# A change to a kernel

A Trainium2 kernel in Tile. Each change is traced through the code before it is run; then its result is given, and at the end why.

## The inputs

From the reference program:

~~~python
D_MODEL = 1024
BATCH = 1
SEQ = 1024
DEPTH = 1
DEC_BATCH = 8
DEC_SEQ = 4
PAST_LEN = 8192
PAGE_SIZE = 128
LRU_BW = 128
D_RNN = (4 * D_MODEL // 3) // LRU_BW * LRU_BW
LRU_BLOCKS = D_RNN // LRU_BW
CONV_W = 4
LRU_C = 8.0
GLA_HEADS = 4
GLA_DK_TOTAL = D_MODEL // 2
GLA_DV_TOTAL = D_MODEL
GLA_DK = GLA_DK_TOTAL // GLA_HEADS
GLA_DV = GLA_DV_TOTAL // GLA_HEADS
GLA_RANK = 16
GLA_TAU = 16.0
GLA_CHUNK = 16
D_FF = ((8 * D_MODEL // 3 + 255) // 256) * 256
EPS = 1e-6
IN_SIZES = (D_RNN, D_RNN, GLA_DK_TOTAL, GLA_DK_TOTAL, GLA_DV_TOTAL, GLA_DV_TOTAL, GLA_RANK, D_MODEL, D_MODEL)
N_IN = sum(IN_SIZES)
kernel_name = "hybrid_rglru_gla_adaln_decode_step"
_drawn_inputs = setup_inputs
def setup_inputs(seed: int = 0) -> dict:
    key = jax.random.key(seed)
    ks = jax.random.split(key, 32)
    nrm = jax.random.normal
    D = D_MODEL
    u = jax.random.uniform(ks[20], (DEPTH, D_RNN), minval=0.9, maxval=0.999)
    s = u ** (1.0 / LRU_C)
    lru_lambda = jnp.log(s) - jnp.log1p(-s)
    return {
        "x_prompt": nrm(ks[0], (BATCH, SEQ, D)),
        "x_sample": nrm(ks[1], (DEC_BATCH, DEC_SEQ, D)),
        "c_prompt": nrm(ks[2], (BATCH, D)),
        "c_sample": nrm(ks[3], (DEC_BATCH, D)),
        "state_conv": nrm(ks[4], (DEPTH, DEC_BATCH, CONV_W - 1, D_RNN)) * 0.5,
        "state_lru": nrm(ks[5], (DEPTH, DEC_BATCH, D_RNN)) * 0.5,
        "state_gla": nrm(ks[6], (DEPTH, DEC_BATCH, GLA_HEADS, GLA_DK, GLA_DV)) * 0.3,
        "norm1_g": 1.0 + 0.05 * nrm(ks[7], (DEPTH, D)),
        "norm2_g": 1.0 + 0.05 * nrm(ks[8], (DEPTH, D)),
        "ada_w": nrm(ks[9], (DEPTH, D, 6 * D)) * (0.3 * D ** -0.5),
        "ada_b": 0.05 * nrm(ks[10], (DEPTH, 6 * D)),
        "w_in": nrm(ks[11], (DEPTH, D, N_IN)) * D ** -0.5,
        "conv_w": nrm(ks[12], (DEPTH, CONV_W, D_RNN)) * CONV_W ** -0.5,
        "conv_b": 0.02 * nrm(ks[13], (DEPTH, D_RNN)),
        "lru_wa": nrm(ks[14], (DEPTH, LRU_BLOCKS, LRU_BW, LRU_BW)) * LRU_BW ** -0.5,
        "lru_ba": 0.02 * nrm(ks[15], (DEPTH, D_RNN)),
        "lru_wx": nrm(ks[16], (DEPTH, LRU_BLOCKS, LRU_BW, LRU_BW)) * LRU_BW ** -0.5,
        "lru_bx": 0.02 * nrm(ks[17], (DEPTH, D_RNN)),
        "lru_lambda": lru_lambda,
        "gla_wa2": nrm(ks[18], (DEPTH, GLA_RANK, GLA_DK_TOTAL)) * GLA_RANK ** -0.5,
        "gla_ba": 1.0 + 0.1 * nrm(ks[19], (DEPTH, GLA_DK_TOTAL)),
        "gla_norm_g": 1.0 + 0.05 * nrm(ks[21], (DEPTH, GLA_DV_TOTAL)),
        "proj_a": nrm(ks[22], (DEPTH, D_RNN, D)) * D_RNN ** -0.5,
        "proj_b": nrm(ks[23], (DEPTH, GLA_DV_TOTAL, D)) * GLA_DV_TOTAL ** -0.5,
        "w_out": nrm(ks[24], (DEPTH, D, D)) * D ** -0.5,
        "ffn_w1": nrm(ks[25], (DEPTH, D, 2 * D_FF)) * D ** -0.5,
        "ffn_w2": nrm(ks[26], (DEPTH, D_FF, D)) * D_FF ** -0.5,
        "final_g": 1.0 + 0.05 * nrm(ks[27], (D,)),
    }
def setup_inputs(seed=0):
    import zlib
    import numpy as np
    out = dict(_drawn_inputs(seed))
    spreads = {}
    factors = {'norm2_g': 6.706, 'lru_ba': 8.0, 'lru_bx': 7.561, 'gla_norm_g': 8.0}
    for name, (base, spread) in spreads.items():
        noise = np.random.default_rng([zlib.crc32(name.encode()), seed]).standard_normal(out[name].shape)
        drawn = base * np.exp(spread * noise) if base else spread * noise
        out[name] = __import__('jax').numpy.asarray(drawn.astype(out[name].dtype))
    for name, factor in factors.items():
        out[name] = (out[name] * factor).astype(out[name].dtype)
    return out
~~~

## The kernel

This version passes the check below. Parts that the changes do not touch are left out, as marked.

~~~python
from contextlib import ExitStack
import concourse.bass as bass
import concourse.tile as tile
from concourse import mybir
from concourse._compat import with_exitstack
F32 = mybir.dt.float32
F32R = mybir.dt.float32r
I32 = mybir.dt.int32
AF = mybir.ActivationFunctionType
OP = mybir.AluOpType
AX = mybir.AxisListType
PSUM = bass.MemoryType.PSUM
P = 128
D = 1024
KD = 8
NR = 10
NH = 4
NF = 22
NB = 8
TS = 4
HP = 512
NS = NB * TS
WID = (HP, HP + NS)
CHUNKS = ([(0, HP)], [(0, 272), (272, 272)])
LEVELS = (64, 32, 16, 8, 4, 2, 1)
EPS = 1e-6
EARLY = 4
AHEAD = 70
GSPLIT = (6, 5)
V_N1, V_N2, V_ADAB, V_CW, V_CB = 0, 8, 16, 64, 104
V_BA, V_BX, V_LAM, V_GBA, V_GN, V_FG = 114, 124, 134, 144, 148, 156
V_TOT = 164
T_UX, T_UG, T_Q, T_K, T_V, T_R, T_GA, T_GB = 0, 10, 20, 24, 28, 36, 44, 52
def bc(ap, shape):
    return ap.to_broadcast(shape)
def at(t, off, *dims):
    one = t[:, off:off + 1]
    return bass.AP(one.tensor, one.offset, [list(one.ap[0])] + [list(d) for d in dims])
@with_exitstack
def hybrid_layer(ctx, tc, I, O):
    nc = tc.nc
    pe, act, dve, pool, sp = nc.tensor, nc.scalar, nc.vector, nc.gpsimd, nc.sync
    def traced():
        return nc.cur_bb.bb.instructions
    def as_written(begin, engines):
        order = mybir.DependencyInfo(mybir.DependencyClass.NoSync, mybir.DependencyReason.DATA)
        for e in engines:
            mine = [i for i in list(traced())[begin:] if i.engine == e]
            for a, b in zip(mine, mine[1:]):
                tc.add_manual_dep(b, a.name, order, reason="as written")
    cp = ctx.enter_context(tc.tile_pool(name="cp", bufs=1))
    wp = ctx.enter_context(tc.tile_pool(name="wp", bufs=3))
    hp = ctx.enter_context(tc.tile_pool(name="hp", bufs=8))
    sbig = ctx.enter_context(tc.tile_pool(name="sbig", bufs=17))
    xp = ctx.enter_context(tc.tile_pool(name="xp", bufs=8))
    tp = ctx.enter_context(tc.tile_pool(name="tp", bufs=6))
    axp = ctx.enter_context(tc.tile_pool(name="axp", bufs=2, space=PSUM))
    def S(name, dt=F32):
        return sbig.tile([P, 2 * 544], dt, tag="S", name=name)
    def T(name, w=544):
        return tp.tile([P, w], F32, tag="t", name=name)
    def ACC(name):
        return tp.tile([P, 544], F32, tag="acc", name="acc" + name, bufs=2)
    mmp = ExitStack()
    mmk = [0, None]
    def mm_pool(banks):
        mmp.close()
        mmk[:] = banks, mmp.enter_context(tc.tile_pool(name=f"mm{banks}", bufs=6 // banks, space=PSUM))
    def mm(name):
        return mmk[1].tile([P, mmk[0], 512], F32, tag="mm", name=name)
    def ax(name):
        return axp.tile([P, 512], F32, tag="ax", name=name)
    ct = cp.tile([P, KD, 9], F32, name="ct")
    sp.dma_start(ct, I["cT"])
    vec = cp.tile([P, V_TOT], F32, name="vec")
    sp.dma_start(vec, I["vec"])
    ident = cp.tile([P, P], F32, name="ident")
    pool.dma_start(ident, I["ident"])
    lmask = cp.tile([P, 5, P], F32, name="lmask")
    bmask = cp.tile([P, NB], F32, name="bmask")
    hlru0 = cp.tile([P, NR, NB], F32, name="hlru0")
    sconv = cp.tile([P, NR, NB, 3], F32, name="sconv")
    def load_later():
        for t, src in (lmask, "lmask"), (bmask, "bmask"), (hlru0, "slru"), (sconv, "sconv"):
            sp.dma_start(t, I[src])
    wa2 = cp.tile([P, NH, P], F32R, name="wa2")
    ones = cp.tile([P, 1], F32, name="ones")
    pool.memset(ones, 1.0)
    eps = cp.tile([P, 1], F32, name="eps")
    pool.memset(eps, EPS)
    root = cp.tile([P, 1], F32, name="root")
    nvec = cp.tile([P, 2 * KD], F32, name="nvec")
    dve.tensor_scalar_mul(nvec, vec[:, V_N1:V_N1 + 2 * KD], -0.5 / D)
    fgw = cp.tile([P, KD], F32, name="fgw")
    rmask = cp.tile([P, 576], F32, name="rmask")
# ... lines 96 to 98 left out
    hist = cp.tile([P, NR, 3], F32, name="hist")
    pool.memset(hist, 0.0)
    hlast = cp.tile([P, NR], F32, name="hlast")
    sfin = cp.tile([P, NH, 256], F32, name="sfin")
    tails = cp.tile([P, NR, 36], F32, name="tails")
    mod = cp.tile([P, 48, 9], F32, name="mod")
    gains = cp.tile([P, 4, KD, 9], F32, name="gains")
    shd = cp.tile([P, 2, KD, NB], F32, name="shd")
    def load_raw(src, n, name):
        raw = wp.tile([P, 1024], F32, tag="raw", name=name + "_raw")
        sp.dma_start(raw[:, :n], src)
        return raw
    def load_w(src, n, name):
        return split_w(load_raw(src, n, name), n, name)
    def split_w(raw, n, name):
        hl = wp.tile([P, 2, 1024], F32R, tag="hl", name=name + "_hl", bufs=3)
        with tc.high_priority(AHEAD):
            act.activation(hl[:, 0, :n], raw[:, :n], AF.Copy)
            dve.tensor_sub(hl[:, 1, :n], raw[:, :n], hl[:, 0, :n].bitcast(F32))
        return hl
    held = {}
    def load_kept(key, src, n, name, last):
        if key in held:
            return held.pop(key)
        hl = load_w(src, n, name)
        if last:
            held[key] = hl
        return hl
    def split_apart(raw, n, name):
        hi, lo = S(name + "_hi", F32R), S(name + "_lo", F32R)
        act.activation(hi[:, :n], raw, AF.Copy)
        dve.tensor_sub(lo[:, :n], raw, hi[:, :n].bitcast(F32))
        return Apart(hi, lo)
    class Apart:
        def __init__(s, *of):
            s.of = of
        def __getitem__(s, at):
            rows, u, cols = at
            return s.of[u][rows, cols]
    def w_in_tile(t, name):
        return load_w(I["w_in"][t], 1024, name)
    def split(dst, src, n):
        act.activation(dst[:, 0:n], src, AF.Copy)
        dve.tensor_sub(dst[:, n:2 * n], src, dst[:, 0:n].bitcast(F32))
    cth = cp.tile([P, KD, 32], F32, name="cth")
    dve.memset(cth, 0.0)
    act.activation(cth[:, :, 0:9], ct, AF.Tanh, scale=0.5)
    dve.scalar_tensor_tensor(cth[:, :, 0:9], cth[:, :, 0:9], 1.0, ct, op0=OP.add, op1=OP.mult)
    def groups(t, n):
        return t.rearrange("p (j g m) -> p j m g", g=4, m=32)[:, :, 0:n, :]
    def ada_load(cc, k):
        raw = S(f"ada{cc}{k}")
        sp.dma_start(raw[:, :1024], I["ada_w"][cc, k])
        return raw
    def ada_loads(cc):
        return [ada_load(cc, k) for k in range(4)]
    def ada_mul(cc, ps, k, raw):
        c = 256 * (k // 2)
        for g in range(4):
            pe.matmul(ps[32 * g:32 * g + 32, c:c + 256], cth[:, 4 * (k % 2) + g, :], raw[:, g * 256:(g + 1) * 256],
                      start=(k % 2 == 0), stop=(k % 2 == 1), skip_group_check=True)
    def ada_row(cc, ps):
        row = T(f"adar{cc}")
        act.activation(row[:, :512], ps, AF.Copy)
        return row
    def ada_turn(cc, row):
        tps = ax(f"adat{cc}")
        for i in range(4):
            pe.transpose(tps[:, i * P:(i + 1) * P], row[:, i * P:(i + 1) * P], ident)
        mo = mod[:, 4 * cc:4 * cc + 4, :]
        dve.tensor_reduce(mo, groups(tps, 9), axis=AX.X, op=OP.add)
        dve.scalar_tensor_tensor(mo, mo, 0.5, bc(vec[:, V_ADAB + 4 * cc:V_ADAB + 4 * cc + 4].unsqueeze(2), [P, 4, 9]),
                                 op0=OP.mult, op1=OP.add)
        ada_derive(cc, mo)
    def ada_chunk(cc):
        ps = ax(f"adaps{cc}")
        for k in range(4):
            ada_mul(cc, ps, k, ada_load(cc, k))
            yield 0.5
        yield 0.0
        ada_turn(cc, ada_row(cc, ps))
        yield 0.5
    def ada_all(cc, raws):
        ps = ax(f"adaps{cc}")
        for k in range(4):
            ada_mul(cc, ps, k, raws[k])
        return ps
    def ada_derive(cc, mo):
        ch, j = cc // 2, 4 * (cc % 2)
        if ch in (1, 4):
            g0 = (V_N1 if ch == 1 else V_N2) + j
            dve.scalar_tensor_tensor(gains[:, ch // 4, j:j + 4, :], mo, 1.0, bc(nvec[:, g0:g0 + 4].unsqueeze(2), [P, 4, 9]),
                                     op0=OP.add, op1=OP.mult)
        if ch in (0, 3):
            sl = shd[:, ch // 3, j:j + 4, :]
            dve.tensor_sub(sl, mo[:, :, 1:9], bc(mo[:, :, 0:1], [P, 4, NB]))
        if ch in (2, 5):
            dve.tensor_scalar_mul(gains[:, 2 if ch == 2 else 3, j:j + 4, :], mo, 0.5)
    def ada_rest():
        for cc in range(4, 12):
            yield from ada_chunk(cc)
    vh = cp.tile([P, 28], F32, name="vh")
    lw = cp.tile([P, 6, NR], F32, name="lw")
    sp4 = cp.tile([P, NR], F32, name="sp4")
    def derive():
        wraw = S("wa2raw")
        w3 = wraw[:, :NH * P].rearrange("p (h m) -> p h m", m=P)
        pool.dma_start(w3, I["wa2"])
        act.activation(wa2, w3, AF.Copy)
        dve.tensor_sub(wa2[96:112], w3[96:112], wa2[96:112].bitcast(F32))
        dve.tensor_scalar_mul(vh[:, 0:20], vec[:, V_BA:V_BA + 20], 0.5)
        dve.tensor_scalar_mul(vh[:, 20:28], vec[:, V_GN:V_GN + 8], -0.25 / 256)
        dve.tensor_scalar_mul(fgw, vec[:, V_FG:V_FG + KD], -0.5 / D)
        lam = vec[:, V_LAM:V_LAM + NR]
        dve.scalar_tensor_tensor(lw[:, 0], lam, -1.0, lam, op0=OP.mult, op1=OP.min)
        act.activation(lw[:, 1], lw[:, 0], AF.Exp)
        dve.tensor_scalar_add(lw[:, 2], lw[:, 1], 2.0)
        dve.reciprocal(lw[:, 2], lw[:, 2])
        dve.tensor_mul(lw[:, 1], lw[:, 1], lw[:, 2])
        dve.tensor_mul(lw[:, 2], lw[:, 1], lw[:, 1])
        dve.memset(lw[:, 3], 1.0 / 17.0)
        for kk in range(7, -1, -1):
            dve.tensor_mul(lw[:, 3], lw[:, 3], lw[:, 2])
            dve.tensor_scalar_add(lw[:, 3], lw[:, 3], 1.0 / (2 * kk + 1))
        dve.tensor_mul(lw[:, 3], lw[:, 3], lw[:, 1])
        dve.tensor_scalar(lw[:, 4], lam, -1.0, 0.0, op0=OP.mult, op1=OP.max)
        dve.scalar_tensor_tensor(lw[:, 5], lw[:, 3], 2.0, lw[:, 4], op0=OP.mult, op1=OP.add)
        dve.tensor_scalar_mul(sp4, lw[:, 5], -4.0)
    def sums(acc, w, name):
        pieces = [(ax("nps" + name)[:, :min(w, HP)], 0, min(w, HP))]
        if w > HP:
            pieces.append((ax("npt" + name)[:, :w - HP], HP, w))
        for ps, lo, hi in pieces:
            for i, a in enumerate(acc):
                pe.matmul(ps, bc(ones, [P, P]), a[:, lo:hi], start=(i == 0), stop=(i == len(acc) - 1))
        return pieces
    def root_of(pieces, w, n, name):
        y, t = T("ry" + name), T("rt" + name)
        for ps, lo, hi in pieces:
            act.activation(y[:, lo:hi], ps, AF.Abs_reciprocal_sqrt, scale=1.0 / n, bias=eps)
        act.activation(t[:, :w], y[:, :w], AF.Square)
        for ps, lo, hi in pieces:
            dve.scalar_tensor_tensor(t[:, lo:hi], ps, n * EPS, t[:, lo:hi], op0=OP.add, op1=OP.mult)
        dve.scalar_tensor_tensor(t[:, :w], t[:, :w], -3.0 * n, y[:, :w], op0=OP.add, op1=OP.mult)
        return t
    def drain(g):
        for _ in g:
            pass
    def chain(*gs):
        for g in gs:
            yield from g
    def weave(g, extra, n):
        for w in g:
            yield w + sum(next(extra, 0.0) for _ in range(n))
    def side(g, extra):
        for w in g:
            next(extra, None)
            yield w
        yield from extra
    def mix(main, fill):
        credit = 0.0
        for want in main:
            credit = min(credit, 3.0) - want
            while credit < 0:
                got = next(fill, None)
                if got is None:
                    break
                credit += got
    def in_time(t, u):
        return t[:, :HP].rearrange("p (m u n) -> p m u n", u=2, n=P)[:, :, u, :]
    class Half:
        def __init__(s, hf):
            s.hf, s.N = hf, WID[hf]
            s.n = "ab"[hf]
            s.whole = (0, s.N, None, None)
            s.parts = [(0, 256, 0, 0), (256, 256, 0, 256)] if hf == 0 else [(0, 272, 0, 0), (272, 272, 1, 0)]
            s.tiled = None if hf == 0 else [(0, 256, 0, 0), (256, 288, 1, 0)]
            s.adas = ada_rest() if hf == 0 else iter(())
            s.early = {}
            s.lr_raw = None
        def ada(s, n):
            return sum(next(s.adas, 0.0) for _ in range(n))
        def pv(s, ps):
            return ps[:, 0, :] if s.hf == 0 else ps[:, :, :272]
        def sv(s, t):
            return t if s.hf == 0 else t.rearrange("p (c n) -> p c n", c=2)
        def cols(s, part):
            return slice(part[0], part[0] + part[1])
        def psv(s, ps, part):
            return s.pv(ps) if part[2] is None else ps[:, part[2], part[3]:part[3] + part[1]]
        def gemm(s, ps, hl, nk, rhs, k0=0, first=True, last=True, part=None, hk=0, split=None):
            N = s.N
            if part is None:
                pieces = split or ([(0, HP, 0, 0)] if s.hf == 0 else s.parts)
            else:
                pieces = [part]
            for kt in range(nk):
                x = rhs[k0 + kt]
                wh = hl[:, 0, (hk + kt) * P:(hk + kt + 1) * P]
                wl = hl[:, 1, (hk + kt) * P:(hk + kt + 1) * P]
                st, en = first and kt == 0, last and kt == nk - 1
                for o, w, bank, off in pieces:
                    out = ps[:, bank, off:off + w]
                    pe.matmul(out, wh, x[:, o:o + w], start=st, stop=False)
                    pe.matmul(out, wh, x[:, N + o:N + o + w], start=False, stop=False)
                    pe.matmul(out, wl, x[:, o:o + w], start=False, stop=en)
        def add_sq(s, acc, x, w, i, name, apart=False):
            if i == 0:
                act.activation(acc[0][:, :w], x, AF.Square)
                return
            sq = T("sq" + name)
            act.activation(sq[:, :w], x, AF.Square)
            if i < KD - 1 or not apart:
                dve.tensor_add(acc[0][:, :w], acc[0][:, :w], sq[:, :w])
            else:
                acc.append(sq)
        def norm(s, acc, w, box, name):
            pieces = sums(acc, w, name)
            yield 5
            box.append(root_of(pieces, w, D, name))
            yield 1.5
        def modulate(s, hs, xs, rb, part, kts, gslot, sh0, name):
            N = s.N
            o, w = part[0], part[1]
            for kt in kts:
                xn = T(f"xn{name}{kt}")
                g0 = gains[:, gslot, kt, 0:1]
                if o + w > HP:
                    e = HP - o
                    sv = lambda t: t.rearrange("p (b t) -> p b t", t=TS)
                    xv = sv(xs[kt][:, e:w])
                    fx = cp.tile([P, NB, TS], F32, tag="fx", name=f"fm{name}{kt}", bufs=2)
                    dve.tensor_mul(fx, xv, sv(rb[:, e:w]))
                    dve.tensor_mul(fx, fx, bc(gains[:, gslot, kt, 1:9].unsqueeze(2), [P, NB, TS]))
                dve.scalar_tensor_tensor(xn[:, :w], xs[kt], g0, rb[:, :w], op0=OP.mult, op1=OP.mult)
                if o + w > HP:
                    dve.tensor_add(sv(xn[:, e:w]), fx, bc(shd[:, gslot, kt, :].unsqueeze(2), [P, NB, TS]))
                s.shift(hs, xn, part, kt, sh0, name)
                yield 0.0
        def shift(s, hs, xn, part, kt, sh0, name):
            N = s.N
            o, w = part[0], part[1]
            b0 = mod[:, sh0 + kt, 0:1]
            if len(hs) <= kt:
                hs.append(hp.tile([P, 2 * 544], F32R, tag="h", name=f"h{name}{kt}"))
            h = hs[kt]
            act.activation(h[:, o:o + w], xn[:, :w], AF.Identity, bias=b0)
            dve.scalar_tensor_tensor(h[:, N + o:N + o + w], xn[:, :w], b0, h[:, o:o + w].bitcast(F32),
                                     op0=OP.add, op1=OP.subtract)
        def load_x(s):
            N = s.N
            s.xs = []
            s.acc = [ACC("1" + s.n)]
            for i in range(4):
                xt = S(f"x{s.n}{i}")
                sp.dma_start(xt[:, :2 * N], I["x" + s.n][:, i * 2 * N:(i + 1) * 2 * N])
                s.xs += [xt[:, :N], xt[:, N:2 * N]]
            for kt in range(KD):
                s.add_sq(s.acc, s.xs[kt], N, kt, f"1{s.n}{kt}", s.hf == 0)
        def norm1_sum(s):
            s.rb1 = []
            yield from s.norm(s.acc, s.N, s.rb1, "1" + s.n)
        def norm1(s):
            box = s.rb1
            s.h = []
            for q in range(2):
                yield from s.modulate(s.h, s.xs, box[0], s.whole, range(4 * q, 4 * q + 4), 0, 0, "1" + s.n)
        def scaled(s, kts):
            xns = {}
            for kt in kts:
                xns[kt] = T(f"xn1{s.n}{kt}")
                dve.scalar_tensor_tensor(xns[kt][:, :s.N], s.xs[kt], gains[:, 0, kt, 0:1], s.rb1[0][:, :s.N], op0=OP.mult, op1=OP.mult)
            return xns
        def begin(s):
            begin = len(traced())
            occupy(rmask, 8)
            s.load_x()
            a2, a0 = ada_loads(2), ada_loads(0)
            s.lr_raw = S("lr_raw")[:, :1024]
            sp.dma_start(s.lr_raw, I["w_lr"])
            ts = (T_Q, T_Q + 1, T_K, T_K + 1)
            raws = [load_raw(I["w_in"][t], 1024, f"early{t}") for t in ts[:2]]
            a3, a1 = ada_loads(3), ada_loads(1)
            raws += [load_raw(I["w_in"][t], 1024, f"early{t}") for t in ts[2:]]
            sums = s.norm1_sum()
            next(sums)
            row = ada_row(2, ada_all(2, a2))
            drain(sums)
            ada_turn(2, row)
            xns = s.scaled(range(4))
# ... lines 389 to 394 left out
            s.h = []
            hl, ps = [None] * 4, [mm(f"early{t}") for t in ts]
            def weights(i):
                hl[i] = (split_w if i < 3 else split_apart)(raws[i], 1024, f"early{ts[i]}")
            def part(i, kt):
                s.gemm(ps[i], hl[i], 1, s.h, kt, kt == 0, False, hk=kt)
# ... lines 401 to 420 left out
            for kt in range(4):
                part(3, kt)
            s.early = {t: (ps[i], hl[i]) for i, t in enumerate(ts)}
            for kt in range(4, 8):
                s.shift(s.h, xns[kt], s.whole, kt, 0, "1" + s.n)
            as_written(begin, (mybir.EngineType.PE, mybir.EngineType.Activation, mybir.EngineType.DVE))
        def lr_weights(s):
            n = s.n
            raw = s.lr_raw if s.hf == 0 else load_raw(I["w_lr"], 1024, "lr" + n)
            hl = S("lr_hl" + n, F32R)
            w = s.lr_w = hl[:, :1024].rearrange("p (k m) -> p k m", m=P)
            r3 = raw.rearrange("p (k m) -> p k m", m=P)
            act.activation(hl[:, :1024], raw, AF.Copy)
            dve.tensor_sub(w[:, :, 32:48], r3[:, :, 32:48], w[:, :, 32:48].bitcast(F32))
            s.lr_ps = mm("lrps" + n)
        def lr_part(s, kt):
            ps, w = s.lr_ps, s.lr_w
            for ci, (o, wd) in enumerate(CHUNKS[s.hf]):
                pe.matmul(ps[:, ci, :wd], w[:, kt, :], s.h[kt][:, o:o + wd], start=(kt == 0), stop=False)
                pe.matmul(ps[:, ci, :wd], w[:, kt, :], s.h[kt][:, s.N + o:s.N + o + wd], start=False, stop=(kt == KD - 1))
        def lr(s):
            n = s.n
            if s.hf:
                s.lr_weights()
            for kt in range(4 * (1 - s.hf), KD):
                s.lr_part(kt)
            ps = s.lr_ps
            yield 3.5
            s.lrt = tp.tile([P, 544], F32R, tag="acc", name="lrt" + n, bufs=2)
            act.activation(s.sv(s.lrt[:, :s.N]), s.pv(ps), AF.Copy)
            lo = s.sv(s.lrt[64:80, :s.N])
            dve.tensor_sub(lo, s.pv(ps)[64:80], lo.bitcast(F32))
        def proj_h(s, t, name, split=None):
            if t in s.early:
                ps, hl = s.early.pop(t)
                s.gemm(ps, hl, 4, s.h, 4, False, True, hk=4)
                return ps
            ps = mm(name)
            s.gemm(ps, w_in_tile(t, name), KD, s.h, split=split)
            return ps
        def by_tiles(s, dst, i, ps, func, **kw):
            d = dst[:, :1024].rearrange("p (u n) -> p u n", u=2)[:, :, i * 256:(i + 1) * 256]
            if s.hf == 0:
                act.activation(d, ps[:, 0, :].rearrange("p (u n) -> p u n", u=2), func, **kw)
            else:
                act.activation(d, ps[:, :, :256], func, **kw)
                act.activation(dst[:, 1024 + i * NS:1024 + (i + 1) * NS], ps[:, 1, 256:288], func, **kw)
        def qk(s, pr, box):
            n, N = f"{s.n}{pr}", s.N
            z, q, k = S("z" + n), S("q" + n), S("k" + n)
            for i in range(2):
                ps = s.proj_h(T_Q + 2 * pr + i, f"qps{n}{i}", s.tiled)
                s.by_tiles(q, i, ps, AF.Copy, scale=float(128 ** -0.5))
                yield 5.2
            for i in range(2):
                h = 2 * pr + i
                ps = mm(f"zps{n}{i}")
                for o, w, ci, off in s.tiled or [(0, HP, 0, 0)]:
                    pe.matmul(ps[:, ci, :w], wa2[:, h, :], s.lrt[:, o:o + w], start=True, stop=True)
                s.by_tiles(z, i, ps, AF.Identity, bias=vec[:, V_GBA + h:V_GBA + h + 1])
            yield 1.8
            for i in range(2):
                ps = s.proj_h(T_K + 2 * pr + i, f"kps{n}{i}", s.tiled)
                s.by_tiles(k, i, ps, AF.Copy)
                yield 5.2
            box += [z, q, k]
        def values(s, pr, vts):
            n, N = f"{s.n}{pr}", s.N
# ... lines 489 to 491 left out
            def tp_(i, c, vt, vs, vf):
# ... lines 493 to 497 left out
                if s.hf:
# ... lines 499 to 501 left out
                    vr = tp.tile([P, 4, NS], F32R, tag="vr", name=f"vr{n}{i}{c}", bufs=2)
# ... lines 503 to 524 left out
        def gla(s, pr, z, q, k, vg, vts):
# ... lines 526 to 563 left out
            if s.hf:
                atts = tp.tile([NS, 64], F32, tag="atts", name="atts" + n, bufs=2)
# ... lines 566 to 573 left out
            def keys():
                for i in range(2):
                    tps = ax(f"ktp{n}{i}")
                    for t in range(4):
                        pe.transpose(tps[:, t * P:(t + 1) * P], ke[:, i * 512 + t * P:i * 512 + (t + 1) * P], ident)
                    act.activation(ktt[:, i * 512:(i + 1) * 512], tps, AF.Copy)
            def smp(t, u, b):
                return t[:, 1024:1088].rearrange("p (s two b) -> p s two b", two=2, b=b)[:, :, u, :]
            def keys_at(t, b):
                return at(t, 0, (2 * b, 256 // b), (512 + b, 2), (1, b))
            def queries_at(t, b):
                return at(t, b, (512 - b, 2), (2 * b, 256 // b), (1, b))
            def packed(w, b):
                return at(w, 0, (2 * b, 256 // b), (b, 2), (1, b)), at(w, 512, (256, 2), (b, 256 // b), (1, b))
            def lev_a(li):
# ... lines 589 to 594 left out
                if lim > 1024:
                    mid = bc(smp(b_, 0, b)[:, :, b - 1:b], [P, NS // b, b])
                    dve.tensor_sub(smp(w, 0, b), mid, smp(b_, 0, b))
                    dve.tensor_sub(smp(w, 1, b), smp(b_, 1, b), mid)
                act.activation(w[:, :lim], w[:, :lim], AF.Exp, scale=1.0 / 16)
                return w, b, lim
            def lev_b(w, b, lim):
                wk, wq = packed(w, b)
                dve.tensor_mul(wk, wk, keys_at(k, b))
                dve.tensor_mul(wq, wq, queries_at(q, b))
                if lim > 1024:
                    dve.tensor_mul(smp(w, 0, b), smp(w, 0, b), smp(k, 0, b))
                    dve.tensor_mul(smp(w, 1, b), smp(w, 1, b), smp(q, 1, b))
            def lev_c(li, w, b, lim):
                sps = ax(f"sps{n}{b}")
                if b >= 32:
                    for e in range(4):
                        for r in range(0, P, b):
                            u, g = r // b % 2, e * 64 // b + r // (2 * b)
                            pe.matmul(sps[r:r + b, e * b:(e + 1) * b], w[:, e * P + r:e * P + r + b],
                                      w[:, 512 + 256 * u + g * b:512 + 256 * u + (g + 1) * b], start=True, stop=True,
                                      skip_group_check=True)
                    return sps, None
                both = lambda t: t.rearrange("p (u n) -> p u n", u=2)
                for e in range(4):
                    pe.matmul(both(sps)[:, :, e * 64:(e + 1) * 64], w[:, e * P:(e + 1) * P],
                              both(w[:, 512:1024])[:, :, e * 64:(e + 1) * 64], start=True, stop=True)
                s2 = None
                if lim > 1024:
                    s2 = ax(f"sqs{n}{b}")
                    for i in range(2):
                        c = 1024 + i * NS
                        up = w[:, c:c + NS].rearrange("p (s two b) -> p s two b", two=2, b=b)[:, :, 1, :]
                        pe.matmul(s2[:NS, i * 16:(i + 1) * 16], w[:, c:c + NS], up, start=True, stop=True)
                return sps, s2
            def lev_d(li, sps, s2):
                b = LEVELS[li]
                def put(dst, src, nq, nt, w, u=0):
                    dst = dst[:nq].rearrange("p (t s two b) -> p t s two b", t=nt, two=2, b=b)[:, :, :, 1 - u, :]
                    msk = bc(lmask[:nq, li - 2, u * 64:u * 64 + w].bitcast(I32).unsqueeze(1), [nq, nt, w])
                    dve.copy_predicated(dst, msk.rearrange("p t (s b) -> p t s b", b=b),
                                        src.rearrange("p (t s b) -> p t s b", t=nt, b=b))
# ... lines 637 to 645 left out
                if s2 is not None:
                    put(atts, s2[:NS, :32], NS, 2, 16)
            wa = lev_a(0)
            pc = None
# ... lines 650 to 664 left out
            for i in range(2):
# ... lines 666 to 669 left out
                for t in range(4):
                    u = t % 2 * 2 + t // 2
                    c = t % 2 * 512 + i * 256 + t // 2 * P
                    for v in range(2):
                        o = (po[v] if s.hf == 0 else po[:, v])[:, u * P:(u + 1) * P]
                        pe.matmul(o, vt[:, u * 256 + v * P:u * 256 + (v + 1) * P], att[:, c:c + P],
                                  start=True, stop=st_prev is None)
                        if st_prev is not None:
                            pe.matmul(o, st_prev[:, v * P:(v + 1) * P], qe[:, c:c + P], start=False, stop=True)
                    ups = ax(f"ups{n}{i}{t}")
                    pe.matmul(ups[:, :256], ktt[:, c:c + P], vt[:, u * 256:(u + 1) * 256],
                              start=True, stop=True)
                    if t == 3 and s.hf == 0:
                        st = sfin[:, h, :]
                    else:
                        st = tp.tile([P, 256], F32, tag="st", name=f"st{n}{i}{t}", bufs=2)
                    if st_prev is None:
                        dve.tensor_copy(st, ups[:, :256])
                    else:
                        ec = c if t % 2 else c + P - 1
                        dve.scalar_tensor_tensor(st, st_prev, e0[:, ec:ec + 1], ups[:, :256], op0=OP.mult, op1=OP.add)
                    st_prev = st
                    yield 0.5
                yield 3
                ot = S(f"o{n}{i}")
                o3 = hv(ot[:, :W2])
                if s.hf == 0:
                    for v in range(2):
                        act.activation(o3[:, v, :HP], po[v], AF.Copy)
                else:
                    act.activation(o3[:, :, :HP], po, AF.Copy)
                if s.hf:
                    pool.dma_start(O["gla_p"][:, h, :], st_prev)
                    vs = vts[2 * i + 1]
                    kr = tp.tile([P, 4, NS], F32R, tag="vr", name=f"kr{n}{i}", bufs=2)
                    kes = bc(ke[:, 1024 + i * NS:1024 + (i + 1) * NS].unsqueeze(1), [P, 2, NS])
                    dve.tensor_copy(kr[:, 0:2, :], kes)
                    dve.tensor_sub(kr[:, 2:4, :], kes, kr[:, 0:2, :].bitcast(F32))
                    qt = T(f"qm{n}{i}")
                    qm = qt[:, :NB * NS].rearrange("p (b j) -> p b j", b=NB)
                    dve.memset(qm, 0.0)
                    dve.tensor_copy(qt[:, :NB * 36].rearrange("p (b j) -> p b j", j=36)[:, :, 0:TS],
                                    qe[:, 1024 + i * NS:1024 + (i + 1) * NS].rearrange("p (b j) -> p b j", j=TS))
                    yield 1
                    tps = ax(f"ktq{n}{i}")
                    pe.transpose(tps[:, :P], kr.rearrange("p a b -> p (a b)").bitcast(F32), ident)
                    kem = S(f"kem{n}{i}", F32R)
                    dve.tensor_mul(kem[:, :1024].rearrange("p (b k) -> p b k", b=NB), bc(tps[:, :P].unsqueeze(1), [P, NB, P]),
                                   bc(bmask.unsqueeze(2), [P, NB, P]))
                    sts = []
                    for g in range(2):
                        s0 = S(f"s0{n}{i}{g}")
                        sp.dma_start(s0[:, :1024], I["sgla"][h, :, g * 1024:(g + 1) * 1024])
                        sts.append(s0)
                    yield 2
                    pos = ax(f"pos{n}{i}")
                    for b in range(NB):
                        g = 32 * (b % 4)
                        pe.matmul(pos[g:g + 32, :256], qm[:, b, :], sts[b // 4][:, (b % 4) * 256:(b % 4 + 1) * 256], start=(b < 4),
                                  stop=(3 < b < 7), skip_group_check=True)
                    pe.matmul(pos[96:128, :256], atts[:, i * NS:(i + 1) * NS], vs[0], start=False, stop=True, skip_group_check=True)
                    osb = T(f"osb{n}{i}")[:, :256]
                    act.activation(osb, pos[:, :256], AF.Copy)
                    for b in range(0, NB, 2):
                        ups = ax(f"upt{n}{i}{b}")
                        for d in range(2):
                            pe.matmul(ups[:, d * 256:(d + 1) * 256], kem[:, (b + d) * P:(b + d + 1) * P], vs[1], start=True, stop=True)
                        for d in range(2):
                            sv = sts[(b + d) // 4][:, ((b + d) % 4) * 256:((b + d) % 4 + 1) * 256]
                            ec = 1024 + i * NS + (b + d) * TS + TS - 1
                            dve.scalar_tensor_tensor(sv, sv, e0[:, ec:ec + 1], ups[:, d * 256:(d + 1) * 256], op0=OP.mult, op1=OP.add)
                        yield 1
                    pot = ax(f"pot{n}{i}")
                    for v in range(2):
                        pe.transpose(pot[:, v * P:(v + 1) * P], osb[:, v * P:(v + 1) * P], ident)
                    dve.tensor_reduce(o3[:, :, HP:], groups(pot[:, :256], NS), axis=AX.X, op=OP.add)
                    for g in range(2):
                        pool.dma_start(O["gla_s"][h, :, g * 1024:(g + 1) * 1024], sts[g][:, :1024])
                os_.append(ot)
            s.os_ += os_
            accs = []
            for i in range(2):
                sq = S(f"osq{n}{i}")
                act.activation(sq[:, :W2], os_[i][:, :W2], AF.Square)
                ac = T(f"oac{n}{i}")
                dve.tensor_add(ac[:, :N], sq[:, :N], sq[:, N:W2])
                accs.append(ac)
            s.oacc = accs
        def head_norm(s, pr):
            n, N, accs = f"{s.n}{pr}", s.N, s.oacc
            os_ = s.os_[2 * pr:2 * pr + 2]
            for i in range(2):
                pieces = sums([accs[i]], N, f"o{n}{i}")
                yield 2
                rb = root_of(pieces, N, 256, f"o{n}{i}")
                o3 = os_[i][:, :2 * N].rearrange("p (v n) -> p v n", v=2)
                dve.tensor_mul(o3, o3, bc(rb[:, :N].unsqueeze(1), [P, 2, N]))
                yield 3
        def r_tiles(s):
            N = s.N
            s.sr = []
            for j in range(8):
                ps = s.proj_h(T_R + j, f"rps{s.n}{j}")
                tr = xp.tile([P, 544], F32, tag="X", name=f"sr{s.n}{j}")
                act.activation(s.sv(tr[:, :N]), s.pv(ps), AF.Tanh, scale=0.5)
                dve.scalar_tensor_tensor(s.sv(tr[:, :N]), s.sv(tr[:, :N]), 1.0, s.pv(ps), op0=OP.add, op1=OP.mult)
                s.sr.append(tr)
                yield 5.2
        def y_b_tiles(s):
            N = s.N
            s.y_b = []
            for j in range(8):
                tr = s.sr[j]
                dve.scalar_tensor_tensor(tr[:, :N], s.os_[j // 2][:, (j % 2) * N:(j % 2 + 1) * N], vh[:, 20 + j:21 + j], tr[:, :N],
                                         op0=OP.mult, op1=OP.mult)
                y = S(f"yb{s.n}{j}", F32R)
                split(y, tr[:, :N], N)
                s.y_b.append(y)
        def lru_x(s, nb):
            N, n = s.N, f"{s.n}{nb}"
            ps = s.proj_h(T_UX + nb, "uxps" + n, s.tiled)
            buf = T("ub" + n, 576)
            for u in range(2):
                src = (ps[:, 0, u * 256:(u + 1) * 256] if s.hf == 0 else ps[:, u, :256]).rearrange("p (m n) -> p m n", m=2)
                act.activation(in_time(buf[:, 3:3 + HP], u), src[:, :, ::-1] if u else src, AF.Copy)
            if s.hf:
                sb = buf[:, 515:571].rearrange("p (b t) -> p b t", t=7)
                act.activation(sb[:, :, 3:7], ps[:, 1, 256:288].rearrange("p (b t) -> p b t", t=TS), AF.Copy)
                pool.tensor_copy(sb[:, :, 0:3], sconv[:, nb])
            pool.tensor_copy(buf[:, 0:3], hist[:, nb])
            if s.hf == 0:
                pool.tensor_copy(hist[:, nb], buf[:, HP:HP + 3])
            else:
                pool.tensor_copy(tails[:, nb, 0:3], buf[:, HP:HP + 3])
                pool.tensor_copy(tails[:, nb, 4:28].rearrange("p (b t) -> p b t", t=3), sb[:, :, 4:7])
            cv = T("cv" + n, 576)
            cw = lambda i: vec[:, V_CW + i * NR + nb:V_CW + i * NR + nb + 1]
            L = HP if s.hf == 0 else 568
            xc = T("xc" + n)
            act.activation(cv[:, :L], buf[:, 0:L], AF.Identity, scale=cw(0), bias=vec[:, V_CB + nb:V_CB + nb + 1])
            for i in (1, 2):
                dve.scalar_tensor_tensor(cv[:, :L], buf[:, i:i + L], cw(i), cv[:, :L], op0=OP.mult, op1=OP.add)
            dve.scalar_tensor_tensor(xc[:, :HP], buf[:, 3:3 + HP], cw(3), cv[:, :HP], op0=OP.mult, op1=OP.add)
            if s.hf:
                dve.scalar_tensor_tensor(xc[:, HP:].rearrange("p (b t) -> p b t", t=TS), sb[:, :, 3:7], cw(3),
                                         cv[:, 512:568].rearrange("p (b t) -> p b t", t=7)[:, :, 3:7], op0=OP.mult, op1=OP.add)
            return xc
        def lru_gate(s, nb, m, xc):
# ... lines 818 to 820 left out
            for g, c in (g1, 0), (g2, P):
                for o, w, bank, off in [(0, HP, 0, 0)] if s.hf == 0 else s.parts:
                    pe.matmul(g[:, bank, off:off + w], gw[:, c:c + P], xc[:, o:o + w], start=True, stop=True)
            tr, ti = T("tr" + n), T("ti" + n)
            act.activation(s.sv(tr[:, :N]), s.pv(g1), AF.Tanh, scale=0.5, bias=vh[:, nb:nb + 1])
            act.activation(s.sv(ti[:, :N]), s.pv(g2), AF.Tanh, scale=0.5, bias=vh[:, 10 + nb:11 + nb])
            dve.scalar_tensor_tensor(ti[:, :N], ti[:, :N], 1.0, xc[:, :N], op0=OP.add, op1=OP.mult)
            a = S("la" + n)
            s4 = sp4[:, nb:nb + 1]
            act.activation(a[:, :N], tr[:, :N], AF.Exp, scale=s4, bias=s4)
            act.activation(tr[:, :N], tr[:, :N], AF.Tanh, scale=s4, bias=s4)
            act.activation(m, a[:, :N], AF.Square)
            dve.scalar_tensor_tensor(m, m, 1.0, tr[:, :N], op0=OP.add, op1=OP.mult)
            return a, ti
        def lru_g(s, nb, beta, a, ti):
            N, n = s.N, f"{s.n}{nb}"
            ps = s.proj_h(T_UG + nb, "ugps" + n)
            gg = T("gg" + n)
            act.activation(s.sv(gg[:, :N]), s.pv(ps), AF.Square)
            dve.scalar_tensor_tensor(s.sv(gg[:, :N]), s.sv(gg[:, :N]), 1.0 / 0.044715, s.pv(ps), op0=OP.add, op1=OP.mult)
            act.activation(gg[:, :N], gg[:, :N], AF.Tanh, scale=0.7978845608028654 * 0.044715)
            dve.scalar_tensor_tensor(s.sv(gg[:, :N]), s.sv(gg[:, :N]), 1.0, s.pv(ps), op0=OP.add, op1=OP.mult)
            dve.tensor_mul(ti[:, :N], ti[:, :N], beta)
            if s.hf:
                a0, b0 = a[:, HP:544:TS], ti[:, HP:544:TS]
                t8 = cp.tile([P, NB], F32, tag="t8", name="t8" + n, bufs=2)
# ... lines 847 to 849 left out
            hh = a[:, 544:544 + N]
            dve.tensor_tensor_scan(hh, a[:, :N], ti[:, :N], hlast[:, nb:nb + 1] if s.hf else 0.0, op0=OP.mult, op1=OP.add)
            if s.hf == 0:
                pool.tensor_copy(hlast[:, nb:nb + 1], hh[:, HP - 1:HP])
# ... lines 854 to 865 left out
        def lru(s):
            N = s.N
            xs, ms, gs = {}, {}, {}
            def gate(nb):
                if nb % 2 == 0:
                    ms[nb // 2] = tp.tile([P, 2 * 544], F32, tag="m2t", name=f"lm{s.n}{nb}", bufs=1)
                m2 = ms[nb // 2]
                gs[nb] = s.lru_gate(nb, m2[:, (nb % 2) * N:(nb % 2 + 1) * N], xs.pop(nb))
                if nb % 2:
                    act.activation(m2[:, :2 * N], m2[:, :2 * N], AF.Sqrt, scale=-0.25)
            def out(nb):
                s.lru_g(nb, ms[nb // 2][:, (nb % 2) * N:(nb % 2 + 1) * N], *gs.pop(nb))
# ... lines 878 to 897 left out
        def merge_b(s):
            N = s.N
            s.mb = []
            for j in range(KD):
                n = f"{s.n}{j}"
                ps = s.proj_h(T_GB + j, "gbps" + n)
                tg = T("gb" + n)
                act.activation(s.sv(tg[:, :N]), s.pv(ps), AF.Tanh, scale=0.5)
                yield 5.2
                p2 = mm("pbps" + n)
                s.gemm(p2, load_w(I["proj_b"][j], 1024, "pb" + n), 8, s.y_b)
                m = xp.tile([P, 544], F32, tag="X", name="mb" + n)
                dve.scalar_tensor_tensor(s.sv(m[:, :N]), s.sv(tg[:, :N]), 1.0, s.pv(p2), op0=OP.add, op1=OP.mult)
                s.mb.append(m)
                yield 5.2
        def merge_a(s):
            N, mb = s.N, s.mb
            s.m = []
            for j in range(KD):
                n = f"{s.n}{j}"
                ps = s.proj_h(T_GA + j, "gaps" + n)
                tg = T("ga" + n)
                act.activation(s.sv(tg[:, :N]), s.pv(ps), AF.Tanh, scale=0.5)
                p2 = mm("paps" + n)
                s.gemm(p2, load_w(I["proj_a"][2 * j], 640, "pa0" + n), 5, s.y_a, 0, True, False)
                s.gemm(p2, load_w(I["proj_a"][2 * j + 1], 640, "pa1" + n), 5, s.y_a, 5, False, True)
                dve.scalar_tensor_tensor(s.sv(tg[:, :N]), s.sv(tg[:, :N]), 1.0, s.pv(p2), op0=OP.add, op1=OP.mult)
                dve.tensor_add(tg[:, :N], tg[:, :N], mb[j][:, :N])
                m = S("m" + n, F32R)
                split(m, tg[:, :N], N)
                s.m.append(m)
        def residual(s, dst, ps, slot, j, src, part, name):
            o, w = part[0], part[1]
# ... lines 931 to 934 left out
            if smp and part[2] is not None:
                e = HP - o
                dve.scalar_tensor_tensor(d[:, :e], pv[:, :e], gains[:, slot, j, 0:1], src[:, :e], op0=OP.mult, op1=OP.add)
                fx = cp.tile([P, NB, TS], F32, tag="fx", name="fx" + name, bufs=2)
                sv = lambda t: t[:, e:w].rearrange("p (b t) -> p b t", t=TS)
# ... lines 940 to 942 left out
            if smp:
                fx = cp.tile([P, NB, TS], F32, tag="fx", name="fx" + name, bufs=2)
# ... lines 945 to 950 left out
        def out_proj(s, part, acc):
            o, w = part[0], part[1]
            for q in range(KD):
# ... lines 954 to 959 left out
                if o == 0:
                    s.x.append(xp.tile([P, 544], F32, tag="X", name="xm" + n))
# ... lines 962 to 964 left out
                yield w * 24 / 2400.0
        def norm2(s, part, acc):
            box = []
            yield from s.norm(acc, part[1], box, f"2{s.n}{part[0]}")
            xs = [t[:, s.cols(part)] for t in s.x]
            for _ in s.modulate(s.h2, xs, box[0], part, range(KD), 1, 24, f"2{s.n}{part[0]}"):
                yield 0.8
# ... lines 972 to 992 left out
        def ffn1_first(s, part, n):
            for f in range(n) if part[0] == 0 else range(n - 1, -1, -1):
                if part[0] == 0:
                    s.act.append(S(f"fa{s.n}{f}", F32R))
                yield from s.pair(f, part, s.act[f])
        def ffn1(s, g, f0=0):
            if f0 == 0:
                s.act = []
            for f in range(11 * g + f0, 11 * g + 11):
                a = S(f"fa{s.n}{f}", F32R)
                yield from s.pair(f, s.whole, a)
                s.act.append(a)
        def ffn2(s, g, part, acc=None):
            o, w = part[0], part[1]
            back = part[2] is not None and o == 0
            fr = part[2] is not None and o > 0
            for q in range(KD):
# ... lines 1010 to 1022 left out
                yield w * 33 / 2400.0
        def finish(s, part, acc, queues=(pool,)):
            o, w = part[0], part[1]
            box = []
# ... lines 1027 to 1083 left out
    A, B = Half(0), Half(1)
    mm_pool(1)
    idle = mm("idle")[:, 0]
    def occupy(src, n):
        for _ in range(n):
            pe.matmul(idle, src[:, :P], src[:, :512], start=True, stop=True, skip_group_check=True)
# ... lines 1090 to 1098 left out
    acc = [ACC("3a")]
# ... lines 1100 to 1115 left out
_OUTS = {
# ... lines 1117 to 1119 left out
def _tiles(w):
    import numpy as np
    k, n = w.shape
    return np.ascontiguousarray(w.reshape(k // P, P, n // P, P).transpose(2, 1, 0, 3).reshape(n // P, P, k))
def _feat(x):
    import numpy as np
    t, f = x.shape
    return x.T.reshape(f // P, P, t).transpose(1, 0, 2)
def _stored():
    import numpy as np
    t = np.arange(HP).reshape(4, P)
    return np.concatenate([t[0], t[2], t[1][::-1], t[3][::-1]])
# ... lines 1132 to 1178 left out
def kernel(**inputs):
# ... lines 1180 to 1184 left out
    I = {k: nc.dram_tensor("in_" + k, v.shape, F32, kind="ExternalInput").ap() for k, v in arrays.items()}
    O = {k: nc.dram_tensor("out_" + k, s, F32, kind="ExternalOutput").ap() for k, s in _OUTS.items()}
# ... lines 1187 to 1205 left out
~~~

## The check

Each version is built for the chip and then run in the instruction-level simulator with its race detector on. The run must end, and the outputs must be finite and agree with the reference within bounds. A version can fail by a data race, a semaphore race, a deadlock, NaN or inf, wrong values, a read of memory that it has not written, or a refusal by the build. The simulator fills memory that was never written with NaN and refuses most reads of bytes that still belong to an earlier tile. Tile gives a tile its slot at its first write; tiles of one tag take their slots in the order in which the code first writes them, while other ready work may be reordered; a deadlock over slots is found when the kernel is built.

## Change 1, to the kernel above

~~~diff
--- before.py
+++ after.py
@@ -224,23 +224,18 @@
         dve.tensor_scalar(lw[:, 4], lam, -1.0, 0.0, op0=OP.mult, op1=OP.max)
         dve.scalar_tensor_tensor(lw[:, 5], lw[:, 3], 2.0, lw[:, 4], op0=OP.mult, op1=OP.add)
         dve.tensor_scalar_mul(sp4, lw[:, 5], -4.0)
-    def sums(acc, w, name):
-        pieces = [(ax("nps" + name)[:, :min(w, HP)], 0, min(w, HP))]
-        if w > HP:
-            pieces.append((ax("npt" + name)[:, :w - HP], HP, w))
-        for ps, lo, hi in pieces:
-            for i, a in enumerate(acc):
-                pe.matmul(ps, bc(ones, [P, P]), a[:, lo:hi], start=(i == 0), stop=(i == len(acc) - 1))
-        return pieces
-    def root_of(pieces, w, n, name):
-        y, t = T("ry" + name), T("rt" + name)
-        for ps, lo, hi in pieces:
+    def sums(ps, acc, lo, hi):
+        for i, a in enumerate(acc):
+            pe.matmul(ps, bc(ones, [P, P]), a[:, lo:hi], start=(i == 0), stop=(i == len(acc) - 1))
+        return ps, lo, hi
+    def roots(pieces, n):
+        for (ps, lo, hi), y, t in pieces:
             act.activation(y[:, lo:hi], ps, AF.Abs_reciprocal_sqrt, scale=1.0 / n, bias=eps)
-        act.activation(t[:, :w], y[:, :w], AF.Square)
-        for ps, lo, hi in pieces:
+        for (ps, lo, hi), y, t in pieces:
+            act.activation(t[:, lo:hi], y[:, lo:hi], AF.Square)
+        for (ps, lo, hi), y, t in pieces:
             dve.scalar_tensor_tensor(t[:, lo:hi], ps, n * EPS, t[:, lo:hi], op0=OP.add, op1=OP.mult)
-        dve.scalar_tensor_tensor(t[:, :w], t[:, :w], -3.0 * n, y[:, :w], op0=OP.add, op1=OP.mult)
-        return t
+            dve.scalar_tensor_tensor(t[:, lo:hi], t[:, lo:hi], -3.0 * n, y[:, lo:hi], op0=OP.add, op1=OP.mult)
     def drain(g):
         for _ in g:
             pass
@@ -313,9 +308,14 @@
             else:
                 acc.append(sq)
         def norm(s, acc, w, box, name):
-            pieces = sums(acc, w, name)
+            ps = ax("nps" + name)
+            pieces = [sums(ps[:, :min(w, HP)], acc, 0, min(w, HP))]
+            if w > HP:
+                pieces.append(sums(ax("npt" + name)[:, :w - HP], acc, HP, w))
             yield 5
-            box.append(root_of(pieces, w, D, name))
+            t = T("rt" + name)
+            roots([(p, acc[0], t) for p in pieces], D)
+            box.append(t)
             yield 1.5
         def modulate(s, hs, xs, rb, part, kts, gslot, sh0, name):
             N = s.N
@@ -758,13 +758,21 @@
         def head_norm(s, pr):
             n, N, accs = f"{s.n}{pr}", s.N, s.oacc
             os_ = s.os_[2 * pr:2 * pr + 2]
+            pieces = []
+            if s.hf:
+                ps = ax("ops" + n)
+                pieces = [sums(ps[:, i * NS:(i + 1) * NS], [accs[i]], HP, N) for i in range(2)]
+            first = sums(ax(f"ops{n}0"), [accs[0]], 0, HP)
+            yield 3
+            ts = [T(f"rt{n}{i}") for i in range(2)]
+            if s.hf:
+                roots([(pieces[i], accs[i], ts[i]) for i in range(2)], 256)
+            second = sums(ax(f"ops{n}1"), [accs[1]], 0, HP)
+            roots([(first, accs[0], ts[0]), (second, accs[1], ts[1])], 256)
             for i in range(2):
-                pieces = sums([accs[i]], N, f"o{n}{i}")
-                yield 2
-                rb = root_of(pieces, N, 256, f"o{n}{i}")
                 o3 = os_[i][:, :2 * N].rearrange("p (v n) -> p v n", v=2)
-                dve.tensor_mul(o3, o3, bc(rb[:, :N].unsqueeze(1), [P, 2, N]))
-                yield 3
+                dve.tensor_mul(o3, o3, bc(ts[i][:, :N].unsqueeze(1), [P, 2, N]))
+            yield 4
         def r_tiles(s):
             N = s.N
             s.sr = []
~~~

### Trace

**Step 1. The hunks.**
- Hunk 1: `sums` now takes a ready PSUM slice and a column range `lo:hi` and returns `(ps, lo, hi)`. `roots` replaces `root_of`; `y` and `t` come from the caller, and `Square` and the last `scalar_tensor_tensor` run per piece.
- Hunk 2: `norm` makes its own `ax` tiles, passes `acc[0]` as `y`, and makes one `T("rt"…)`. Tags: "ax" (2 banks), "acc" (2 slots), "t" (6 slots).
- Hunk 3: `head_norm` handles both heads together. For half B the 32 sample columns of both heads share one bank. `accs[i]` serves as `y`, two `rt` tiles are live together, and the yields become 3 and 4.

**Step 2. Does `norm` overwrite `acc[0]` before the sums have read it?**
Half A: w = 512, one piece (0, 512). `begin` gives `acc` two members, since `add_sq` with `apart` runs `acc.append(sq)` at i = 7. Matmul 0 reads `acc[0][:, 0:512]` with start, and matmul 1 reads `acc[1]` with stop. Only then does `roots` run `act.activation(y[:, lo:hi], ps, …)` with `y = acc[0]`. That activation reads `ps`, so it depends on the last matmul as well as on the write-after-read of `acc[0]`.

Half B, first norm: w = 544, pieces (0, 512) and (512, 544). Both `sums` calls precede the yield, so both ranges are read before either is overwritten. The second slice is `[:, :32]`, matching `a[:, 512:544]`. Half B in parts: w = 272, one piece (0, 272). The order is a data dependence in each case.

**Step 3. Are the values of `roots` unchanged?**
The old code wrote y = rsqrt(ps/n + eps), t = y², t = (ps + n·EPS)·t, t = (t − 3n)·y. The new code does the same on `lo:hi`. `Square` reads `y[:, lo:hi]` written by the loop before it. The loop over all squares precedes the Vector loop, and the piece ranges are disjoint within a shared `t`: 0:512 and 512:544. Every column below w is written, so the `modulate` read `rb[:, :w]` meets no unwritten byte. Each Vector instruction takes `ps` as its only PSUM tensor input; the Trainium skill's PSUM page allows at most one.

**Step 4. `head_norm`, half A, by hand.**
`s.hf` is 0, `pieces` is empty and N = 512. `first` reads `accs[0][:, 0:512]` into one bank. After the yield, `second` reads `accs[1][:, 0:512]` into the other. `roots` handles both, and each `ts[i]` is written over 0:512. The multiply reads `ts[i][:, :512]`, exactly the bytes written.

**Step 5. `head_norm`, half B.**
N = 544. The bank `ps` receives columns 0:32 from `accs[0][:, 512:544]` and 32:64 from `accs[1][:, 512:544]`. `first` holds the other bank over 0:512. After the yield, `roots` on the pieces writes `accs[0][:, 512:544]` and `accs[1][:, 512:544]`, plus the same columns of the two `ts`.

Does that destroy what `second` needs? `second` reads `accs[1][:, 0:512]`, which is disjoint from 512:544. The final `roots` then writes 0:512 of each. Together each `ts[i]` covers 0:544, so the multiply is covered.

**Step 6. Two started matmuls in one bank.**
Both are one-matmul groups, since `[accs[i]]` has length one and start and stop are both true. The second start clears bits over the bank × quadrants but leaves the data of columns 0:32, as the PSUM page of the Trainium skill says of `first_mm`. No later accumulation goes to 0:32, so the cleared bits do not matter. ScalarE reads follow PE writes through Tile's same-bank dependencies. Values stand.

**Step 7. Can the "ax" slots lock?**
Half B holds `ps` and `first` over the yield; the old `sums` held `nps` and `npt` there, also two. After the yield, `second` needs a bank. The last readers of `ps` are the Vector instructions of `roots(pieces)`, written before `second` and needing nothing from it. If a filler writes an "ax" tile during the yield, it too takes a bank after these readers or after those of `first`. `first` is read only in the last `roots`, along with `second`. A filler that takes the bank of `ps` keeps it until it finishes. A fill step such as `ada_turn` writes and reads its tile in one go. `ada_chunk`, though, can stay open across yields, holding one bank until it resumes. Its tile during A would leave one bank: `first` in A takes it, then `second` would wait. In A the old code took one `ax` tile per head in turn. Whether an ada chunk is open then depends on lines 1027 to 1083, left out; the fills of `s.adas` there cannot be read.

**Step 8. The "t" slots.**
Old peak in `head_norm`: `oac1`, `ry0`, `rt0`, since `oac0` was free after its sum; three. New peak: `oac0`, `oac1`, `rt0`, `rt1`; four of six, with two instead of one held over the yield. A filler keeping three T tiles across its own yields could make `rt1` wait. `lru` keeps `xc` in `xs` and `ti` in `gs` between steps, so this is a real margin loss. `r_tiles`, by contrast, holds only `xp` tiles, and `proj_h` none in T. The pairing of `head_norm` with a fill is left out, as is most of `lru`, so no lock follows from printed lines. In `norm` the pressure falls: one T tile instead of two.

**Step 9. The "acc" slots.**
`acc[0]` is now released after `roots` rather than after the sums, so it lives over `yield 5`. `lrt` shares the two slots. In `begin`, `acc1a` is finished by `drain(sums)` before `lr` writes `lrta`; `acc1b` then finds that slot free. A's second and third accumulators follow one another, as the FFN reads `h2`, which comes from the completed norm. A third simultaneous holder would need an interleaving that the printed code does not display.

**Step 10. Names and order in `begin`.**
The local `sums = s.norm1_sum()` shadows the helper only inside `begin`; `norm` still resolves the outer one. `next(sums)` stops at `yield 5`, `ada_row` and `ada_all` follow, and `drain` runs `roots`. PE holds `nps` in one bank and `adaps2` in the other; `adat2` comes after both are read. `as_written` chains agree with this order: no instruction waits on a later one of its own queue. The one remaining user that could call `root_of` is `finish`, left out; its `box = []` has the shape used with `s.norm`.

**Step 11. Weighing.**
Values, coverage, bank use and in-place order all close. The residual risk is a slot lock in "t" (step 8), then in "ax" (step 7), both possible only with unseen interleavings. The riskiest new access is the overwrite of `accs[1][:, 512:544]` before `second`; it is closed by `second = sums(ax(f"ops{n}1"), [accs[1]], 0, HP)`, which reads other columns. The forecast is that the version should pass, with deadlock the likeliest failure.

Verdict before the run: it passes the check (chance of passing: 69 in 100).

### Result

The version passed the check.

## Why change 1 passed

A near version deadlocked:

~~~text
DeadlockException: Deadlock detected!
Tile nptob0_9083 (needed by I-9086, InstMatmult from kernel.py::234) is waiting for a slot of tag 'ax' of pool 'axp' (bufs=2); all of that tag's slots are held by npsob00_9081, npsob01_9082.
Tile lwb2_raw_10097 (needed by I-10098, InstDMACopy from kernel.py::109) is waiting for a slot of tag 'raw' of pool 'wp' (bufs=3); all of that tag's slots are held by lwb0_raw_9665, lwb1_raw_9683, ugpsb1_raw_9992.
Tile ugpsb1_hl_9994 (needed by I-9995, InstActivation from kernel.py::116) is waiting for a slot of tag 'hl' of pool 'wp' (bufs=3); all of that tag's slots are held by ugpsb0_hl_9802, uxpsb2_hl_9719, uxpsb3_hl_9908.
[cut]
~~~

From that version to this one (the hunks that bear on the fault; one other is left out):

~~~diff
--- before.py
+++ after.py
@@ -225,24 +225,16 @@
         dve.scalar_tensor_tensor(lw[:, 5], lw[:, 3], 2.0, lw[:, 4], op0=OP.mult, op1=OP.add)
         dve.tensor_scalar_mul(sp4, lw[:, 5], -4.0)
-    def sums(of, w, name):
-        pieces = [(ax(f"nps{name}{h}")[:, :min(w, HP)], h, 0, min(w, HP)) for h in range(len(of))]
-        if w > HP:
-            rest = ax("npt" + name)
-            pieces += [(rest[:, h * NS:(h + 1) * NS], h, HP, w) for h in range(len(of))]
-        for ps, h, lo, hi in pieces:
-            for i, a in enumerate(of[h]):
-                pe.matmul(ps, bc(ones, [P, P]), a[:, lo:hi], start=(i == 0), stop=(i == len(of[h]) - 1))
-        return pieces
-    def roots(pieces, ys, w, n, name):
-        ts = [T(f"rt{name}{h}") for h in range(len(ys))]
-        for ps, h, lo, hi in pieces:
-            act.activation(ys[h][:, lo:hi], ps, AF.Abs_reciprocal_sqrt, scale=1.0 / n, bias=eps)
-        for y, t in zip(ys, ts):
-            act.activation(t[:, :w], y[:, :w], AF.Square)
-        for ps, h, lo, hi in pieces:
-            dve.scalar_tensor_tensor(ts[h][:, lo:hi], ps, n * EPS, ts[h][:, lo:hi], op0=OP.add, op1=OP.mult)
-        for y, t in zip(ys, ts):
-            dve.scalar_tensor_tensor(t[:, :w], t[:, :w], -3.0 * n, y[:, :w], op0=OP.add, op1=OP.mult)
-        return ts
+    def sums(ps, acc, lo, hi):
+        for i, a in enumerate(acc):
+            pe.matmul(ps, bc(ones, [P, P]), a[:, lo:hi], start=(i == 0), stop=(i == len(acc) - 1))
+        return ps, lo, hi
+    def roots(pieces, n):
+        for (ps, lo, hi), y, t in pieces:
+            act.activation(y[:, lo:hi], ps, AF.Abs_reciprocal_sqrt, scale=1.0 / n, bias=eps)
+        for (ps, lo, hi), y, t in pieces:
+            act.activation(t[:, lo:hi], y[:, lo:hi], AF.Square)
+        for (ps, lo, hi), y, t in pieces:
+            dve.scalar_tensor_tensor(t[:, lo:hi], ps, n * EPS, t[:, lo:hi], op0=OP.add, op1=OP.mult)
+            dve.scalar_tensor_tensor(t[:, lo:hi], t[:, lo:hi], -3.0 * n, y[:, lo:hi], op0=OP.add, op1=OP.mult)
     def drain(g):
         for _ in g:
@@ -762,9 +759,18 @@
             n, N, accs = f"{s.n}{pr}", s.N, s.oacc
             os_ = s.os_[2 * pr:2 * pr + 2]
-            pieces = sums([[a] for a in accs], N, "o" + n)
-            yield 4
-            for i, rb in enumerate(roots(pieces, accs, N, 256, "o" + n)):
+            pieces = []
+            if s.hf:
+                ps = ax("ops" + n)
+                pieces = [sums(ps[:, i * NS:(i + 1) * NS], [accs[i]], HP, N) for i in range(2)]
+            first = sums(ax(f"ops{n}0"), [accs[0]], 0, HP)
+            yield 3
+            ts = [T(f"rt{n}{i}") for i in range(2)]
+            if s.hf:
+                roots([(pieces[i], accs[i], ts[i]) for i in range(2)], 256)
+            second = sums(ax(f"ops{n}1"), [accs[1]], 0, HP)
+            roots([(first, accs[0], ts[0]), (second, accs[1], ts[1])], 256)
+            for i in range(2):
                 o3 = os_[i][:, :2 * N].rearrange("p (v n) -> p v n", v=2)
-                dve.tensor_mul(o3, o3, bc(rb[:, :N].unsqueeze(1), [P, 2, N]))
+                dve.tensor_mul(o3, o3, bc(ts[i][:, :N].unsqueeze(1), [P, 2, N]))
             yield 4
         def r_tiles(s):
~~~

Nothing breaks because half B's three bank requests never overlap beyond the two slots of tag "ax" (`bufs=2`). In half B, `ps` holds the 32 sample columns of both heads and `first` holds head 0's 512 columns: two tiles. `roots([(pieces[i], accs[i], ts[i]) for i in range(2)], 256)` is written next. It is the last reader of `ps`, and it needs no further "ax" tile. Only then does `second = sums(ax(f"ops{n}1"), [accs[1]], 0, HP)` write the third tile, so it can take the freed slot. The overwrite of `accs` is safe too: the sample pieces touch columns 512 to 544, while `second` reads 0 to 512.

The near version's `sums` made one `ax(f"nps{name}{h}")` per head and then `rest = ax("npt" + name)`, and its `roots` ran `Square` over `[:, :w]`, so the last reads of the two head tiles needed the third tile too. The message names that state: `nptob0_9083` waits for tag 'ax', held by `npsob00_9081` and `npsob01_9082`. The "raw" and "hl" waits are likely stuck behind it. The deciding rule is that Tile frees a slot only after all accesses to its tile; the code's `bufs=2` sets the count, and the message shows both slots held.

On a chip. No chip run of this version is shown, and a pass in the simulator leaves that open.

The trace in hindsight. Step 7 decided it: "The last readers of `ps` are the Vector instructions of `roots(pieces)`, written before `second`". Its counts hold: two "ax" tiles over the yield in half B.

One slip in step 3: "Each Vector instruction takes `ps`". Of the two per piece, the first takes it; the last reads only `t` and `y`, so the conclusion stands.

Step 10's "one remaining user" that could call `root_of` was a guess, since several other places are left out. Steps 7 and 8 left fills in unseen lines open, and step 9's accumulator order rested on left-out lines. The pass settles these doubts for this build: no slot lock and no missing name.

To carry over. When a change batches several PSUM reductions before their readers, and the last readers of the first tiles need the later ones too, count the tiles of the tag written before the first release against `bufs`, for the widest case, here half B with its extra sample piece.
